# Rebalanced weight-split buffers, instruction order at the entry to the up-projection, and the residual adds of the down-projection

A Trainium2 kernel in Tile, reviewed for correctness before it was run.

## The reference

~~~python
import math
import jax, jax.numpy as jnp
from jax import lax
import numpy as np
D_MODEL = 1024
BATCH = 1
SEQ = 512
DEPTH = 1
HEAD_DIM = 64
SWA_HEADS = 8
SWA_KV_HEADS = 2
SWA_GROUP = SWA_HEADS // SWA_KV_HEADS
WINDOW = 128
DIFF_HEADS = 4
DIFF_VDIM = 2 * HEAD_DIM
BLOCK = 128
D_FF = 2816
CONV_WIDTH = 3
RMS_EPS = 1e-6
NEG_INF = -1e30
SWA_Q = SWA_HEADS * HEAD_DIM
SWA_KV = SWA_KV_HEADS * HEAD_DIM
DIFF_QK = DIFF_HEADS * 2 * HEAD_DIM
DIFF_V = DIFF_HEADS * DIFF_VDIM
IN_COLS = SWA_Q + 2 * SWA_KV + 2 * DIFF_QK + DIFF_V + 2 * D_MODEL
kernel_name = "hybrid_swa_sink_diffattn_alibi_convffn_adaln"
def _rmsnorm(x, g):
    xf = x.astype(jnp.float32)
    y = xf * lax.rsqrt(jnp.mean(xf * xf, axis=-1, keepdims=True) + RMS_EPS)
    return (y * g.astype(jnp.float32)).astype(x.dtype)
def _alibi_slopes(n):
    return jnp.array([2.0 ** (-8.0 * (i + 1) / n) for i in range(n)], dtype=jnp.float32)
def _sliding_window_attention(q, k, v, sinks, slopes):
    b, s, _, d = q.shape
    nb = s // BLOCK
    qb = q.reshape(b, nb, BLOCK, SWA_KV_HEADS, SWA_GROUP, d)
    def with_prev(t):
        tb = t.reshape(b, nb, BLOCK, SWA_KV_HEADS, d)
        prev = jnp.concatenate([jnp.zeros_like(tb[:, :1]), tb[:, :-1]], axis=1)
        return jnp.concatenate([prev, tb], axis=2)
    kb, vb = with_prev(k), with_prev(v)
    scores = jnp.einsum('bnqkgd,bnskd->bnkgqs', qb, kb).astype(jnp.float32) * (d ** -0.5)
    qi = jnp.arange(BLOCK)[:, None]
    kj = jnp.arange(2 * BLOCK)[None, :]
    delta = qi + BLOCK - kj
    key_pos = jnp.arange(nb)[:, None, None] * BLOCK - BLOCK + kj[None]
    valid = (delta >= 0) & (delta < WINDOW) & (key_pos >= 0)
    bias = -slopes[:, :, None, None] * delta.astype(jnp.float32)
    scores = jnp.where(valid[None, :, None, None], scores + bias, NEG_INF)
    sink = jnp.broadcast_to(sinks.astype(jnp.float32).reshape(SWA_KV_HEADS, SWA_GROUP, 1, 1),
                            scores.shape[:-1] + (1,))
    probs = jax.nn.softmax(jnp.concatenate([scores, sink], axis=-1), axis=-1)[..., :-1]
    out = jnp.einsum('bnkgqs,bnskd->bnqkgd', probs.astype(v.dtype), vb)
    return out.reshape(b, s, SWA_HEADS * d)
def _diff_attention(q, k, v, lam, lam_init, subln_g, slopes):
    b, s = q.shape[:2]
    nb = s // BLOCK
    qb = jnp.moveaxis(q.reshape(b, nb, BLOCK, DIFF_HEADS, 2, HEAD_DIM), 1, 0)
    key_pos = jnp.arange(s)
    scale = HEAD_DIM ** -0.5
    def block_fn(args):
        qblk, n = args
        scores = jnp.einsum('bqhmd,bshmd->bhmqs', qblk, k).astype(jnp.float32) * scale
        q_pos = n * BLOCK + jnp.arange(BLOCK)
        delta = q_pos[:, None] - key_pos[None, :]
        scores = scores - slopes[:, None, None, None] * delta.astype(jnp.float32)
        scores = jnp.where(delta >= 0, scores, NEG_INF)
        p = jax.nn.softmax(scores, axis=-1)
        a = p[:, :, 0] - lam * p[:, :, 1]
        return jnp.einsum('bhqs,bshe->bqhe', a.astype(v.dtype), v)
    out = lax.map(block_fn, (qb, jnp.arange(nb)))
    out = jnp.moveaxis(out, 0, 1).reshape(b, s, DIFF_HEADS, DIFF_VDIM)
    out = _rmsnorm(out, subln_g) * (1.0 - lam_init)
    return out.reshape(b, s, DIFF_V)
def _conv_ffn(h, w_up, conv_w, conv_b, w_down):
    u = h @ w_up
    a, g = jnp.split(u, 2, axis=-1)
    s = a.shape[1]
    ap = jnp.pad(a, ((0, 0), (CONV_WIDTH - 1, 0), (0, 0)))
    a = ap[:, 0:s] * conv_w[0] + ap[:, 1:s + 1] * conv_w[1] + ap[:, 2:s + 2] * conv_w[2] + conv_b
    return (jax.nn.gelu(a, approximate=False) * g) @ w_down
def setup_inputs(seed: int = 0) -> dict:
    key = jax.random.key(seed)
    ks = jax.random.split(key, 20)
    nrm = lambda k, shape, s: jax.random.normal(k, shape, jnp.float32) * s
    D = D_MODEL
    return {
        "x": nrm(ks[0], (BATCH, SEQ, D), 1.0),
        "c": nrm(ks[1], (BATCH, D), 1.0),
        "w_ada": nrm(ks[2], (DEPTH, D, 6 * D), 0.5 * D ** -0.5),
        "b_ada": nrm(ks[3], (DEPTH, 6 * D), 0.02),
        "norm1_g": 1.0 + nrm(ks[4], (DEPTH, D), 0.02),
        "w_in": nrm(ks[5], (DEPTH, D, IN_COLS), D ** -0.5),
        "swa_sinks": nrm(ks[6], (DEPTH, SWA_HEADS), 1.0),
        "diff_lambda": nrm(ks[7], (DEPTH, 4, HEAD_DIM), 0.1),
        "diff_subln_g": 1.0 + nrm(ks[8], (DEPTH, DIFF_VDIM), 0.02),
        "w_branch_swa": nrm(ks[9], (DEPTH, SWA_Q, D), SWA_Q ** -0.5),
        "w_branch_diff": nrm(ks[10], (DEPTH, DIFF_V, D), DIFF_V ** -0.5),
        "w_out": nrm(ks[11], (DEPTH, D, D), D ** -0.5),
        "norm2_g": 1.0 + nrm(ks[12], (DEPTH, D), 0.02),
        "w_up": nrm(ks[13], (DEPTH, D, 2 * D_FF), D ** -0.5),
        "conv_w": nrm(ks[14], (DEPTH, CONV_WIDTH, D_FF), CONV_WIDTH ** -0.5),
        "conv_b": nrm(ks[15], (DEPTH, D_FF), 0.02),
        "w_down": nrm(ks[16], (DEPTH, D_FF, D), D_FF ** -0.5),
        "final_g": 1.0 + nrm(ks[17], (D,), 0.02),
    }
def reference(x, c, w_ada, b_ada, norm1_g, w_in, swa_sinks, diff_lambda, diff_subln_g,
              w_branch_swa, w_branch_diff, w_out, norm2_g, w_up, conv_w, conv_b, w_down, final_g):
    b, s, _ = x.shape
    sizes = [SWA_Q, SWA_KV, SWA_KV, DIFF_QK, DIFF_QK, DIFF_V, D_MODEL, D_MODEL]
    points = [int(p) for p in np.cumsum(sizes)[:-1]]
    slopes_swa = _alibi_slopes(SWA_HEADS).reshape(SWA_KV_HEADS, SWA_GROUP)
    slopes_diff = _alibi_slopes(DIFF_HEADS)
    cs = jax.nn.silu(c)
    for l in range(DEPTH):
        mod = cs @ w_ada[l] + b_ada[l]
        shift1, scale1, gate1, shift2, scale2, gate2 = [m[:, None, :] for m in jnp.split(mod, 6, axis=-1)]
        h = _rmsnorm(x, norm1_g[l]) * (1.0 + scale1) + shift1
        proj = h @ w_in[l]
        qa, ka, va, qd, kd, vd, ga, gd = jnp.split(proj, points, axis=-1)
        out_a = _sliding_window_attention(
            qa.reshape(b, s, SWA_HEADS, HEAD_DIM),
            ka.reshape(b, s, SWA_KV_HEADS, HEAD_DIM),
            va.reshape(b, s, SWA_KV_HEADS, HEAD_DIM),
            swa_sinks[l], slopes_swa)
        lam_init = 0.8 - 0.6 * math.exp(-0.3 * l)
        lp = diff_lambda[l].astype(jnp.float32)
        lam = jnp.exp(jnp.sum(lp[0] * lp[1])) - jnp.exp(jnp.sum(lp[2] * lp[3])) + lam_init
        out_d = _diff_attention(
            qd.reshape(b, s, DIFF_HEADS, 2, HEAD_DIM),
            kd.reshape(b, s, DIFF_HEADS, 2, HEAD_DIM),
            vd.reshape(b, s, DIFF_HEADS, DIFF_VDIM),
            lam, lam_init, diff_subln_g[l], slopes_diff)
        merged = (jax.nn.sigmoid(ga) * (out_a @ w_branch_swa[l])
                  + jax.nn.sigmoid(gd) * (out_d @ w_branch_diff[l]))
        x = x + gate1 * (merged @ w_out[l])
        h2 = _rmsnorm(x, norm2_g[l]) * (1.0 + scale2) + shift2
        x = x + gate2 * _conv_ffn(h2, w_up[l], conv_w[l], conv_b[l], w_down[l])
    return _rmsnorm(x, final_g)
_drawn_inputs = setup_inputs
def setup_inputs(seed=0):
    import zlib
    import numpy as np
    out = dict(_drawn_inputs(seed))
    spreads = {}
    factors = {'norm1_g': 8.0,
     'swa_sinks': 100.505,
     'diff_lambda': 3.973,
     'diff_subln_g': 27.309,
     'norm2_g': 8.0,
     'conv_b': 22.233,
     'final_g': 24.826}
    for name, (base, spread) in spreads.items():
        noise = np.random.default_rng([zlib.crc32(name.encode()), seed]).standard_normal(out[name].shape)
        drawn = base * np.exp(spread * noise) if base else spread * noise
        out[name] = __import__('jax').numpy.asarray(drawn.astype(out[name].dtype))
    for name, factor in factors.items():
        out[name] = (out[name] * factor).astype(out[name].dtype)
    return out
~~~

## The kernel before

This version passed the check below.

Parts that the change does not touch are left out, as marked.

~~~python
from contextlib import ExitStack
import concourse.bass as bass
import concourse.tile as tile
from concourse import mybir
from concourse.masks import make_identity
from concourse._compat import with_exitstack
F32 = mybir.dt.float32
F32R = mybir.dt.float32r
AF = mybir.ActivationFunctionType
ALU = mybir.AluOpType
PSUM = bass.MemoryType.PSUM
P = 128
D = 1024
S = 512
KT = D // P
NT = S // P
DFF = 2816
FT = DFF // P
EPS = 1e-6
NEG = -1e30
LAM_INIT = 0.2
SWA_PAIRS = 4
DIFF_HEADS = 4
WB = 4
HP = 100000
ST = 6
ADA_EVERY = 7
ADA_EASY = 20
ADA_START = 16
G1_AT = 12
STAT_LAG = 10
NORM_LAG = 16
SWA_FILL = (0, 3, 6, 2, 2, 2, 2, 3)
DIFF_FILL = (3, 2, 4, 2)
NCOL = 161
TILE_QA, TILE_QD, TILE_KD, TILE_GA, TILE_GD = -2, 2, 6, 10, 18
@with_exitstack
def kernel_body(
    ctx: ExitStack,
    tc: tile.TileContext,
    x: bass.AP,
# ... lines 42 to 56 left out
):
# ... lines 58 to 60 left out
    def pool(name, bufs=1, space=None, stack=ctx):
        kw = {} if space is None else {"space": space}
        return stack.enter_context(tc.tile_pool(name=name, bufs=bufs, reuse_waits="tile", **kw))
    cpool = pool("const")
    big = pool("big")
    wp = pool("w")
    ps = pool("ps", space=PSUM)
    def bank(tag, bufs, shape, name, dt=F32):
        return ps.tile(shape, dt, tag=tag, bufs=bufs, name=name)
# ... lines 70 to 77 left out
    def raw_tile(shape, name):
        return wp.tile(shape, F32, tag="raw", bufs=4, name=name)
    def split_pair(raw, shape, name):
        hi = wp.tile(shape, F32R, tag="whi", bufs=WB, name=name + "_h")
        lo = wp.tile(shape, F32R, tag="wlo", bufs=WB, name=name + "_l")
# ... lines 83 to 85 left out
        nc.scalar.copy(hi, src)
        nc.vector.tensor_sub(lo, src, hi.bitcast(F32))
    def mm3(o, lh, ll, rh, rl, start, stop):
        nc.tensor.matmul(o, lh, rh, start=start, stop=False)
        nc.tensor.matmul(o, lh, rl, start=False, stop=False)
        nc.tensor.matmul(o, ll, rh, start=False, stop=stop)
    def mm3_rows(groups):
        for a, b, start, stop in ((0, 0, True, False), (0, 1, False, False), (1, 0, False, True)):
            for o, lhs, rhs in groups:
                nc.tensor.matmul(o, lhs[a], rhs[b], start=start, stop=stop)
    ident = cpool.tile([P, P], F32, name="ident")
    make_identity(nc, ident)
    ones = cpool.tile([P, P], F32, name="ones")
    nc.gpsimd.memset(ones, 1.0)
    warm = cpool.tile([P, 1], F32, name="warm")
    nc.vector.memset(warm, 0.0)
    nc.scalar.activation(warm, warm, AF.Exp)
    mhalf = cpool.tile([P, 4], F32, name="mhalf")
    nc.gpsimd.memset(mhalf, -0.5)
    cols = cpool.tile([P, NCOL], F32, name="cols")
    nc.scalar.dma_start(cols, columns)
    ccol, bsh, bsc1 = cols[:, 0:8], cols[:, 8:16], cols[:, 16:24]
    blate, n1g, n2g = cols[:, 24:56], cols[:, 56:64], cols[:, 64:72]
    cv, sublnc = cols[:, 72:160], cols[:, 160:161]
    sink = cpool.tile([P, 8], F32, name="sink")
    lamv = cpool.tile([P, 4, 64], F32, name="lamv")
    def rstd_start(ssq, n, d, wpool, plus=None):
        ms = wpool.tile([P, n], F32, tag="rs_a", bufs=3, name="ms")
        if plus is None:
            nc.vector.tensor_scalar(ms, ssq, 1.0 / d, EPS, ALU.mult, ALU.add)
        else:
            nc.vector.scalar_tensor_tensor(ms, ssq, 1.0 / d, plus, ALU.mult, ALU.add)
        r0 = wpool.tile([P, n], F32, tag="rs_c", bufs=3, name="r0")
        nc.gpsimd.tensor_tensor(r0, ms, mhalf[:, :n], ALU.pow)
        return ms, r0
    def rstd_end(dst, ms, r0, n, wpool):
        t = wpool.tile([P, n], F32, tag="rs_b", bufs=3, name="rt")
# ... lines 123 to 128 left out
    def root_start(ssq, d, wpool, plus):
        r0 = wpool.tile([P, 1], F32, tag="rs_c", bufs=3, name="r0")
        nc.scalar.activation(r0, ssq, AF.Sqrt, bias=plus, scale=1.0 / d)
        ms = wpool.tile([P, 1], F32, tag="rs_a", bufs=3, name="ms")
# ... lines 133 to 141 left out
    def parts_of(n):
        a = big.tile([P, 6, S], F32R, tag=f"h{n}A", name=f"hT{n}A")
        b = big.tile([P, 2, S], F32R, tag=f"h{n}B", name=f"hT{n}B")
# ... lines 145 to 148 left out
    xT = big.tile([P, KT // 2, 2 * S], F32, tag="qa", name="xT")
    adaw, w0, wts = {}, {}, {}
    def load_ada(k):
        if k % 4 < 2:
            adaw[k] = big.tile([P, 2, D], F32, tag=("outh", "outl")[k % 4], name=f"adaw{k}")
        else:
            adaw[k] = pp.tile([P, 2, D], F32, tag="adaw", bufs=2, name=f"adaw{k}")
# ... lines 156 to 175 left out
    FEATURES = {0: 0, 5: 1, 1: 2, 2: 3}
    TOKENS = {3: 0, 4: 1, 6: 2, 7: 3}
    man = ExitStack()
    man.enter_context(tc.manual_schedule(engines={nc.vector.engine, nc.scalar.engine, nc.tensor.engine, nc.gpsimd.engine}))
    def keep_warm(n):
        for i in range(n):
            nc.tensor.matmul(acc[5][:, :P], ones, ones, start=True, stop=True)
    keep_warm(10)
    cs = cpool.tile([P, 8], F32, name="cs")
# ... lines 185 to 188 left out
    csb = big.tile([P, D], F32, tag="row", name="csb")
# ... lines 190 to 197 left out
    cb = cpool.tile([P, 8], F32, name="cb")
    nc.vector.tensor_mul(cb, bsc1, n1g)
    nc.vector.tensor_copy(csb[:, :S], acc[0])
    mods = {k: pp.tile([P, 16], F32, tag="mod", bufs=3, name=f"mod{k}") for k in range(KT)}
# ... lines 202 to 208 left out
    def split_hi(k):
        pl, nb = (wp, WB) if k % 2 == 0 else (pp, 2)
        wts[k] = [pl.tile([P, D], F32R, tag=g, bufs=nb, name=f"{g}0{k}") for g in ("whi", "wlo")]
        nc.scalar.copy(wts[k][0], w0[k])
    def split_lo(k):
        nc.vector.tensor_sub(wts[k][1], w0[k], wts[k][0].bitcast(F32))
    NB = P
# ... lines 216 to 229 left out
    sqs = [pp.tile([P, 2 * S], F32, tag="sq", bufs=4, name=f"sq{p}") for p in range(KT // 2)]
# ... lines 231 to 239 left out
    rst = pp.tile([P, NT], F32, name="rst")
# ... lines 241 to 245 left out
    rstb = pp.tile([P, S], F32, name="rstb")
    hfs, tiles = {}, {}
    ALL = slice(0, S)
    def scale_x(k, sl=ALL):
        nc.vector.tensor_mul(x_of(k)[:, sl], x_of(k)[:, sl], (rstb if k else acc[7])[:, sl])
    def h_tile(k, which, sl=ALL):
        if k not in hfs:
            hfs[k] = pp.tile([P, S], F32, tag="hf", bufs=2, name=f"hf{k}")
# ... lines 254 to 278 left out
    keep_warm(4)
    for sl in (slice(0, S // 2), slice(S // 2, S)):
        scale_x(0, sl)
        h_tile(0, 0, sl)
# ... lines 283 to 302 left out
    qsc = cpool.tile([P, 4], F32, name="qsc")
    for i in range(4):
        nc.gpsimd.memset(qsc[0:64, i : i + 1], 2.0 ** (i - 2))
        nc.gpsimd.memset(qsc[64:128, i : i + 1], 2.0 ** (i + 2))
    dsw = cpool.tile([P, 256], F32, name="dsw")
    nc.gpsimd.iota(dsw, [[1, 256]], base=-128, channel_multiplier=-1, allow_small_or_imprecise_dtypes=True)
    nc.gpsimd.affine_select(dsw, dsw, [[-1, 256]], ALU.is_ge, NEG, base=128, channel_multiplier=1)
    nc.gpsimd.affine_select(dsw, dsw, [[1, 256]], ALU.is_gt, NEG, base=0, channel_multiplier=-1)
    ddf = cpool.tile([P, 512], F32, name="ddf")
    nc.gpsimd.iota(ddf, [[1, 512]], base=-384, channel_multiplier=-1, allow_small_or_imprecise_dtypes=True)
    nc.gpsimd.affine_select(ddf, ddf, [[-1, 512]], ALU.is_ge, NEG, base=384, channel_multiplier=1)
    va = big.tile([P, NT, P], F32, tag="kvB", name="va")
    man.close()
# ... lines 316 to 318 left out
    qa = big.tile([P, 4, 2, S], F32R, tag="qa", name="qa")
    ka = big.tile([P, 2, S], F32R, tag="kvA", name="ka")
    outa = [big.tile([P, 4, S], F32R, tag=f"out{g}", name=f"outa{g}") for g in "hl"]
# ... lines 322 to 332 left out
    vv = [big.tile([P, DIFF_HEADS, S], F32R, tag=f"vv{g}", name=f"vv{g}") for g in "hl"]
    vaT = big.tile([P, S], F32, tag="sq2", name="vaT")
# ... lines 335 to 348 left out
    with tc.issue_after(tiles[KT - 1, 0].ins):
        nsink = cpool.tile([P, 8], F32, name="nsink")
# ... lines 351 to 387 left out
    def after(n, fn):
        later.append([n, fn])
    def steps(o, wts, rhs, nk, k0=0, cl=slice(0, P)):
        wh, wl = wts
        for k in range(nk):
# ... lines 393 to 398 left out
    def swa_scores(i, n0):
        if n0 == 0:
            c = pairs[i] = Pair()
            c.mx, c.nm, c.lsum, c.es = (
                ap.tile([P, 2, NT], F32, tag=t, bufs=2, name=f"{t}{i}") for t in ("mx", "nm", "lsum", "es")
            )
            c.sb = [ap.tile([P, 2, P], F32, tag="st0", bufs=2, name=f"st{i}_0")]
            c.sb += [ap.tile([P, 2, 256], F32, tag="st", bufs=ST, name=f"st{i}_{n}") for n in range(1, NT)]
# ... lines 407 to 409 left out
        for n in (n0, n0 + 1):
            w = P if n == 0 else 2 * P
            k0 = max(0, n - 1) * P
            qs, ks = slice(n * P, (n + 1) * P), slice(k0, k0 + w)
            mm3_rows([
                (
# ... lines 416 to 448 left out
    def swa_transpose(i, j):
        c = pairs[i]
        pt = ap.tile([P, 1024], F32, tag=("aTh", "aTl")[j], bufs=2, name=f"pT{i}_{j}")
# ... lines 452 to 461 left out
    def swa_values(i):
        o = vbank(f"oa{i}")
        for kb in (0, 2, 1, 3):
            w = P if kb == 3 else 2 * P
            for j in range(2):
                hd = slice(64 * j, 64 * j + 64)
                nc.tensor.matmul(
                    o[hd, kb * P : kb * P + w], va[:, kb, hd], pairs[i].pT[j][:, kb * 256 : kb * 256 + w],
# ... lines 470 to 479 left out
    def add_head(h):
        def q(wts):
            t = heads[h] = ap.tile([P, 4, S], F32R, tag="qk", bufs=2, name=f"qk{h}")
# ... lines 483 to 492 left out
    AW = 384
    def diff_scores(*ss):
# ... lines 495 to 511 left out
        for s, sps, w in ops:
            h, n = divmod(s, NT)
            mx = ap.tile([P, 2], F32, tag="dmx", bufs=3, name=f"dmx{h}_{n}")
            pm = []
            for m in range(2):
                st = ap.tile([P, w], F32, tag="st", bufs=ST, name=f"sd{h}_{n}_{m}")
# ... lines 518 to 523 left out
    def diff_softmax(s):
        with tc.high_priority(offset=HP):
# ... lines 526 to 528 left out
            lsum = ap.tile([P, 2], F32, tag="dls", bufs=3, name=f"dls{h}_{n}")
# ... lines 530 to 539 left out
    def diff_transpose(s):
        h, n = divmod(s, NT)
        if n == 0:
            aTs[h] = [ap.tile([P, 1664], F32R, tag=g, bufs=2, name=f"{g}{h}") for g in ("aTh", "aTl")]
# ... lines 544 to 549 left out
    def diff_values(h):
        aTh, aTl = aTs[h]
        o = vbank(f"od{h}")
        for k in range(NT):
            q0 = k * P
            mm3(
                o[:, q0:], vv[0][:, h, k * P : (k + 1) * P], vv[1][:, h, k * P : (k + 1) * P],
                aTh[:, k * AW + q0 : k * AW + 512], aTl[:, k * AW + q0 : k * AW + 512],
                k == 0, k == NT - 1,
            )
        sq = big.tile([P, S], F32, tag="sq2", name=f"sq{h}")
        of = big.tile([P, S], F32, tag=("kvA", "kvB")[h % 2], name=f"of{h}")
        nc.scalar.activation(sq, o, AF.Square)
        nc.scalar.activation(of, o, AF.Copy, scale=sublnc)
        def stats():
# ... lines 565 to 567 left out
            rs = ap.tile([P, NT], F32, tag="drs", bufs=2, name=f"drs{h}")
# ... lines 569 to 577 left out
    late_mod = cpool.tile([P, 32], F32, name="late_mod")
# ... lines 579 to 586 left out
    def add_gate_a(j):
# ... lines 588 to 601 left out
        def branch(wts):
            o = fbank(f"pA{j}")
            rhs = [[outa[b][:, k] for k in range(4)] for b in range(2)]
            yield from steps(o, wts, rhs, 4, cl=slice(j % 2 * P, j % 2 * P + P))
            nc.vector.scalar_tensor_tensor(ta[:, j], ta[:, j], 1.0, o, ALU.add, ALU.mult)
        units.append((lambda: load_tile(TILE_GA + j, f"wga{j}"), gate))
# ... lines 608 to 621 left out
    with tc.issue_after(pairs[0].last.ins):
        swa_softmax(0)
        lp = cpool.tile([P, 2, 64], F32, name="lp")
        ls = cpool.tile([P, 2], F32, name="ls")
        nlam = cpool.tile([P, 1], F32, name="nlam")
# ... lines 627 to 652 left out
    ta = big.tile([P, KT, S], F32, tag="qa", name="ta")
# ... lines 654 to 686 left out
    at.close()
    bp = pool("mlp")
    def gpart(i, shape, name, dt=F32):
        if i < 2:
            return big.tile(shape, dt, tag=("vvh", "vvl")[i], name=name)
        return bp.tile(shape, dt, tag=f"gT{i}", name=name)
    mg = [[bp.tile([P, 2, S], F32R, tag="gx", bufs=5, name=f"mg{i}{b}") for b in "hl"] for i in range(2)]
    mg += [[bp.tile([P, 2, S], F32R, tag="gx", bufs=5, name="mg2h"), bp.tile([P, 2, S], F32R, tag="y", name="mg2l")]]
    mg += [[bp.tile([P, 2, S], F32R, tag="fgb", name="mg3h"), gpart(5, [P, 2, S], "mg3l", F32R)]]
# ... lines 696 to 718 left out
    def add_merge(j):
# ... lines 720 to 728 left out
        def branch(wts):
            o = sbank(f"pB{j}")
            rhs = [[vv[b][:, k] for k in range(4)] for b in range(2)]
            yield from steps(o, wts, rhs, 4, cl=slice(j % 2 * P, j % 2 * P + P))
            td = tds[j]
            nc.vector.scalar_tensor_tensor(td, td, 1.0, o, ALU.add, ALU.mult)
# ... lines 735 to 750 left out
    def brow(dst, src):
        nc.gpsimd.dma_start(dst, src.partition_broadcast(P))
    TAIL = 3
    xnp = [gpart(i, [P, 2, D], f"xn{i}") for i in range(2)]
# ... lines 755 to 757 left out
    g2row = big.tile([P, D], F32, tag="row", name="g2row")
    spread_rows(g2row, g2c, "pg2")
    g2b = [g2row[:, hf * S : (hf + 1) * S] for hf in range(2)]
    x1 = big.tile([P, NT, D], F32, tag="qa", name="x1")
# ... lines 762 to 775 left out
    def tok_proj(acc, lh, ll, wts, nk, done, half_done=None):
        def step(k, t, hfs=(0, 1)):
# ... lines 778 to 780 left out
            for hf in hfs:
                sl = slice(hf * S, (hf + 1) * S)
                nc.tensor.matmul(acc[t][hf], a, wh[:, sl], start=k == 0, stop=False)
                nc.tensor.matmul(acc[t][hf], a, wl[:, sl], start=False, stop=False)
            for hf in hfs:
                sl = slice(hf * S, (hf + 1) * S)
                nc.tensor.matmul(acc[t][hf], b, wh[:, sl], start=False, stop=k == nk - 1)
        for k in range(nk - TAIL):
# ... lines 789 to 797 left out
    bh = big.tile([P, 3, 4, 256], F32R, tag="hhA", name="bh")
    bl = big.tile([P, 3, 4, 256], F32R, tag="hlA", name="bl")
# ... lines 800 to 802 left out
    def add_and_stat(acc, dst, x, wpool, name):
        ss = []
        for hf in range(2):
            sl = slice(hf * S, (hf + 1) * S)
            nc.vector.tensor_add(dst[:, sl], x[:, sl], acc[hf])
            sq = wpool.tile([P, S], F32, tag="sq2", bufs=1, name=f"sq{name}{hf}")
            s1 = wpool.tile([P, 1], F32, tag="ss2", bufs=8, name=f"ss{name}{hf}")
# ... lines 810 to 813 left out
        rs = wpool.tile([P, 1], F32, tag="rs2", bufs=4, name=f"rs{name}")
        rstd_m2(rs, ss[1], 1, D, wpool, plus=ss[0])
        return rs
    NPR, H = FT // 2, S // 2
# ... lines 818 to 821 left out
    early_w = [
        big.tile([P, 2, 4, 256], F32R, tag=g, name=f"early{i}") for i, g in enumerate(("kvA", "kvB", "outh", "outl"))
    ]
    W, R = {}, {}
    def load_raw(dst, blocks):
        nc.sync.dma_start(dst, upblock(*blocks[0]))
        for blk in blocks[1:]:
            nc.gpsimd.dma_start(dst, upblock(*blk), accum_op=ALU.add)
        return dst
    def gx4(name):
        return bp.tile([P, 4, 256], F32, tag="gx", bufs=5, name=name)
# ... lines 833 to 840 left out
    SRC = dict(p1="a11", m5="s1", m6="s1", p2="a12", m7="s3", p3="s1", p4="a22")
    def sum_w(J, name):
        src = R[J, SRC[name]]
        nc.vector.tensor_add(src, src, R[J, "a11" if name == "m6" else "a12"])
    def cast_w(J, name):
        W[J, name] = [
            wp.tile([P, 4, 256], F32R, tag=g, bufs=WB, name=f"{name}_{J}_{g}") for g in ("whi", "wlo")
        ]
        nc.scalar.copy(W[J, name][0], R[J, SRC[name]])
    def low_w(J, name):
        hi, lo = W[J, name]
        nc.vector.tensor_sub(lo, R[J, SRC[name]], hi.bitcast(F32))
    def prep(J, name, dst=None):
        if dst is not None:
            split(dst[0], dst[1], R[J, SRC[name]])
            W[J, name] = dst
            return
        if name in ("m6", "p3"):
            sum_w(J, name)
        cast_w(J, name)
        low_w(J, name)
    load_a(0, 0)
    load_a(0, 1)
    load_a(1, 0)
    load_a(1, 1)
    st = gpart(3, [P, 2, 4, 256], "s1_t1")
    t1n = st[:, 1]
    R[0, "s1"] = load_raw(st[:, 0], [(0, 1, 0), (0, 1, 1)])
    for i, name in enumerate(("p1", "p2")):
        prep(0, name, (early_w[i][:, 0], early_w[i][:, 1]))
        W[1, name] = early_w[2 + i][:, 0], early_w[2 + i][:, 1]
    tt = [
        big.tile([P, 2, 4, 256], F32R, tag=g, name=f"t{i + 1}") for i, g in enumerate(("kvA", "kvB", "outh", "outl"))
    ]
    b11, b21 = (big.tile([P, 4, 256], F32, tag=f"h{g}B", name=f"braw{n}") for g, n in (("h", "11"), ("l", "21")))
    bU0 = [fbank("up0"), fbank("up1")]
    bX = [sbank("up2"), sbank("up3")]
    bU1 = [sbank("up4"), vbank("up5")]
    bV = []
    T = dict(
        p1=(bh[:, 0], bl[:, 0]), p2=(bh[:, 1], bl[:, 1]), p3=(bh[:, 2], bl[:, 2]),
        m5=(tt[0][:, 0], tt[0][:, 1]), m6=(tt[1][:, 0], tt[1][:, 1]), m7=(tt[2][:, 0], tt[2][:, 1]),
        p4=(tt[3][:, 0], tt[3][:, 1]),
    )
    def psum(J, name):
        if name in ("m5", "p3"):
            b, h = bV, J % 2
        elif name == "p2":
            b, h = bX, J % 2
# ... lines 890 to 893 left out
    def mul_slot(J, name, us=(0, 1)):
# ... lines 895 to 897 left out
        for u in us:
            cu = slice(u * P, (u + 1) * P)
            for k in range(4):
                for x, (w, b) in enumerate(((wh, bh_), (wh, bl_), (wl, bh_))):
                    nc.tensor.matmul(
                        o[u], w[:, k, cu], b[:, k], start=name in ("p1", "m5", "p2") and k == 0 and x == 0,
                        stop=k == 3 and x == 2, skip_group_check=True,
                    )
# ... lines 906 to 918 left out
    def behind(J, name):
        o = [] if name == "c22" else psum(J, name)
        g2 = g22[:, J % 2] if name in ("m5", "m7", "c22") else None
        if name == "p1":
            av[J] = big.tile([P, 2, S], F32, tag=("hhB", "hlB")[J % 2], name=f"a{J}")
        a = av[J]
        lo, hi = slice(0, H), slice(H, S)
        for u in range(2):
            cc = grow(2 * J + u)
            if name == "p1":
                nc.scalar.copy(a[:, u, lo], o[u])
            elif name == "m5":
                nc.scalar.copy(g2[:, u], o[u])
            elif name == "m6":
                nc.scalar.copy(a[:, u, hi], o[u])
            elif name == "p2":
# ... lines 935 to 945 left out
    def out_step(t, k, hfs=(0, 1)):
        wh, wl = wo[k]
        a, b = (m[k][:, t * P : (t + 1) * P] for m in (mgh, mgl))
        for hf in hfs:
            sl = slice(hf * S, (hf + 1) * S)
            nc.tensor.matmul(oacc[t][hf], a, wh[:, sl], start=k == 0, stop=False)
            nc.tensor.matmul(oacc[t][hf], a, wl[:, sl], start=False, stop=False)
        for hf in hfs:
            sl = slice(hf * S, (hf + 1) * S)
            nc.tensor.matmul(oacc[t][hf], b, wh[:, sl], start=False, stop=k == KT - 1)
    ssq, r2, xns = {}, {}, {}
    def add_x(t, hf):
        sl = slice(hf * S, (hf + 1) * S)
        nc.vector.tensor_add(x1[:, t, sl], x1[:, t, sl], oacc[t][hf])
    def square2(t, hfs=(0, 1)):
        for hf in hfs:
            sq = big.tile([P, S], F32, tag="sq2", name=f"sqo{t}{hf}")
            ssq[t, hf] = bp.tile([P, 1], F32, tag="ss2", bufs=8, name=f"sso{t}{hf}")
# ... lines 964 to 966 left out
    def norm_a(t):
        r2[t] = root_start(ssq[t, 1], D, bp, ssq[t, 0])
    def norm_b(t):
        rs = bp.tile([P, 1], F32, tag="rs2", bufs=4, name=f"rso{t}")
        root_end(rs, *r2[t], bp)
        xns[t] = xnp[t // 2][:, t % 2]
        return rs
# ... lines 974 to 992 left out
    def ks(g):
        return slice(2 * (g % 2), 2 * (g % 2) + 2)
    def early(g, part):
        src = (b11, b21)[g // 2][:, ks(g)]
# ... lines 997 to 1003 left out
        else:
            nc.vector.tensor_sub(lo, src, hi.bitcast(F32))
    def hi_t(i, src, q=slice(0, 4)):
        nc.scalar.copy(tt[i][:, 0, q], src[:, q])
    def lo_t(i, src, q=slice(0, 4)):
        nc.vector.tensor_sub(tt[i][:, 1, q], src[:, q], tt[i][:, 0, q].bitcast(F32))
    for k in range(KT - TAIL):
        for t in range(NT):
            out_step(t, k)
    last = range(KT - TAIL, KT)
    man = ExitStack()
    man.enter_context(tc.manual_schedule(engines={nc.vector.engine, nc.scalar.engine, nc.tensor.engine, nc.gpsimd.engine}))
    V, q0, q1 = nc.vector, ks(0), ks(1)
    def hi_early(i):
        nc.scalar.copy(W[1, f"p{i}"][0], R[1, f"a1{i}"])
    def lo_early(i, q):
        hi, lo = W[1, f"p{i}"]
        V.tensor_sub(lo[:, q], R[1, f"a1{i}"][:, q], hi[:, q].bitcast(F32))
    hi_early(1)
    lo_early(1, slice(0, 4))
    cast_w(0, "m5")
    low_w(0, "m5")
    hi_early(2)
    for k in last:
        out_step(0, k)
    add_x(0, 0)
    add_x(0, 1)
    square2(0)
    lo_early(2, q0)
    norm_a(0)
    lo_early(2, q1)
    norm_c(0, norm_b(0))
    for k in last:
        out_step(1, k)
    add_x(1, 0)
    add_x(1, 1)
    square2(1)
    sum_w(0, "m6")
    norm_a(1)
    norm_c(1, norm_b(1))
    for k in last:
        out_step(2, k)
    add_x(2, 0)
    add_x(2, 1)
    out_step(3, last[0], (0,))
    tps = {g: turn2(0, g) for g in (0, 1)}
    for k in last[1:]:
        out_step(3, k, (0,))
    for k in last:
        out_step(3, k, (1,))
    square2(2, (0,))
    early(0, "act")
    square2(2, (1,))
    early(0, "vec")
    early(1, "vec")
    early(0, "hi")
    early(1, "act")
    early(1, "hi")
    norm_a(2)
    early(0, "lo")
    add_x(3, 0)
    early(1, "lo")
    square2(3, (0,))
    add_x(3, 1)
    square2(3, (1,))
    for g in (2, 3):
        tps[g] = turn2(0, g)
    mul_slot(0, "p1")
    early(2, "vec")
    norm_a(3)
    early(3, "vec")
    for g in (2, 3):
        early(g, "act")
        early(g, "hi")
    norm_halves(2, norm_b(2))
    rs_last = norm_b(3)
    norm_halves(3, rs_last)
    early(2, "lo")
# ... lines 1082 to 1091 left out
    gT4 = [g.rearrange("p (q a) s -> p q a s", a=2) for g in gT]
    def grow(j):
        return gT[j // 4][:, j % 4]
    fgb = bp.tile([P, D], F32, tag="fgb", name="fgbr")
    pairs2 = bp.tile([P, 2 * S], F32, tag="y", name="pairs2")
    g22 = pairs2.rearrange("p (b u n) -> p b u n", b=2, u=2)
    tps = {g: turn2(2, g) for g in (0, 1)}
    mul_slot(0, "p2", (0,))
    for g in (0, 1):
        for kk in range(2):
            mod_one(b12[:, ks(g)], tps[g], g, kk)
    for g in (2, 3):
        tps[g] = turn2(2, g)
    mul_slot(0, "p2", (1,))
    mul_slot(1, "p1", (1,))
    mul_slot(1, "p2")
    bV += [tbank("up6"), tbank("up7")]
    for q in (q0, q1):
        V.tensor_sub(t1n[:, q], b11[:, q], b12[:, q])
    hi_t(0, t1n, q0)
    for kk in range(2):
        mod_one(b22[:, q0], tps[2], 2, kk)
    hi_t(0, t1n, q1)
    for kk in range(2):
        mod_one(b22[:, q1], tps[3], 3, kk)
    cast_w(0, "m6")
    lo_t(0, t1n, q0)
    lo_t(0, t1n, q1)
    mul_slot(0, "m5")
    for q in (q0, q1):
        V.scalar_tensor_tensor(t1n[:, q], t1n[:, q], -1.0, b22[:, q], ALU.mult, ALU.subtract)
        hi_t(1, t1n, q)
    behind(0, "p1")
    nc.scalar.copy(bh[:, 2], b22)
    nc.scalar.activation(warm, rs_last, AF.Gelu, scale=0.0)
    low_w(0, "m6")
    lo_t(1, t1n, q0)
    lo_t(1, t1n, q1)
    mul_slot(0, "m6")
    sum_w(0, "p3")
    cast_w(0, "p3")
    V.tensor_sub(bl[:, 2], b22, bh[:, 2].bitcast(F32))
    behind(0, "m5")
    V.tensor_sub(b12, b22, b12)
    hi_t(2, b12)
    low_w(0, "p3")
    mul_slot(0, "p3")
    V.scalar_tensor_tensor(b21, t1n, -1.0, b21, ALU.mult, ALU.subtract)
    cast_w(0, "m7")
    lo_t(2, b12)
    behind(0, "m6")
    hi_t(3, b21)
    low_w(0, "m7")
    mul_slot(0, "m7")
    lo_t(3, b21)
    cast_w(1, "m5")
    low_w(1, "m5")
    behind(0, "p3")
    mul_slot(1, "m5")
    cast_w(0, "p4")
    sum_w(1, "m6")
    low_w(0, "p4")
    behind(0, "p2")
    behind(0, "m7")
    mul_slot(0, "p4")
    behind(1, "p1")
    cast_w(1, "m6")
    conv_bias(0, 0)
    low_w(1, "m6")
    mul_slot(1, "m6")
    behind(1, "m5")
    sum_w(1, "p3")
    conv_bias(0, 1)
    conv_taps(0, 0)
    cast_w(1, "p3")
    low_w(1, "p3")
    behind(1, "m6")
    cast_w(1, "m7")
    conv_taps(0, 1)
    mul_slot(1, "p3")
    low_w(1, "m7")
    conv_gelu(0, 0)
    conv_gelu(0, 1)
    mul_slot(1, "m7")
    load_a(2, 0)
    cast_w(2, "p1")
    behind(0, "c22")
    low_w(2, "p1")
    behind(0, "p4")
    behind(1, "p2")
    mul_slot(2, "p1")
    behind(1, "p3")
    cast_w(1, "p4")
    load_s1(2)
    load_a(2, 1)
    load_s3(2)
    load_a22(2)
    cast_w(2, "m5")
    low_w(1, "p4")
    behind(1, "m7")
    conv_bias(1, 0)
    conv_bias(1, 1)
    low_w(2, "m5")
    mul_slot(1, "p4")
    sum_w(2, "m6")
    conv_taps(1, 0)
    cast_w(2, "m6")
    low_w(2, "m6")
    behind(2, "p1")
    cast_w(2, "p2")
    low_w(2, "p2")
    conv_gelu(1, 0)
    conv_taps(1, 1)
# ... lines 1205 to 1207 left out
    man.close()
    slots = [(J, n) for J in range(2, NPR) for n in ("p1", "m5", "m6", "p2", "m7", "p3", "p4")][1:]
    ahead = [x for x in slots if x not in W]
    loads = []
    for J in range(3, NPR):
        loads += [(J, lambda J=J, f=f: f(J)) for f in (lambda J: load_a(J, 0), load_s1, lambda J: load_a(J, 1), load_s3, load_a22)]
    for x in range(2):
        prep(*ahead.pop(0))
    rows_at = (44,)
    for i, (J, name) in enumerate(slots):
        if i == 20:
            late = ExitStack()
            late.enter_context(tc.manual_schedule(engines={nc.vector.engine, nc.gpsimd.engine}))
        if i in rows_at:
            late = ExitStack()
# ... lines 1223 to 1237 left out
        if ahead:
            prep(*ahead.pop(0))
    root_table(grow(FT - 1)[:, 0:1])
    grp = [(p, min(p + 2, NPR)) for p in range(0, NPR, 2)]
    wd4 = wdown.rearrange("(q a p) n -> p q a n", a=2, p=P)
    dX, dZ, dY, dW = eight("dc")
    cbuf = [big.tile([P, 2048], F32, tag=g, name=f"chain_{g}") for g in ("kvA", "kvB", "outh", "outl")]
# ... lines 1245 to 1248 left out
    s2 = big.tile([P, NPR, H], F32, tag="hhA", name="s2")
    s4 = big.tile([P, NPR, H], F32, tag="hlA", name="s4")
    second = {g: big.tile([P, 2, S], F32, tag=t, name=f"b22_{g}") for g, t in enumerate(("hhB", "hlB"))}
    m1 = pairs2.rearrange("p (t n) -> p t n", n=S)
    e = cbuf[1][:, 1024:2048].rearrange("p (t n) -> p t n", n=S)
    e2 = cbuf[3][:, 1024:2048].rearrange("p (t n) -> p t n", n=S)
    def wblock(g, a, hf):
        return wd4[:, grp[g][0] : grp[g][1], a, hf * S : (hf + 1) * S]
# ... lines 1257 to 1275 left out
    def add_s4(g):
        sl = slice(*grp[g])
        nc.vector.tensor_sub(s4[:, sl], s2[:, sl], ablock(g, 1, 0))
    def add_s3(g):
        nc.vector.tensor_sub(ablock(g, 0, 1), s2[:, slice(*grp[g])], ablock(g, 1, 1))
    passes = [
        ("m1", dX, chained, lambda g: ablock(g, 0, 0), (0, 1), add_s2),
        ("m5", dZ, chained, lambda g: ablock(g, 0, 1), (1, 1), add_s4),
        ("m6", dY, chained, lambda g: s2[:, slice(*grp[g])], (1, 0), add_s3),
        ("p2", dX, streamed, lambda g: ablock(g, 1, 0), None, None),
        ("p3", dZ, seconds, lambda g: s4[:, slice(*grp[g])], (0, 1), None),
        ("m7", dW, thirds, lambda g: ablock(g, 0, 1), None, None),
        ("p4", dW, chained, lambda g: ablock(g, 1, 1), None, None),
    ]
    first = {"m1", "m5", "m6", "m7"}
    parts = {}
    def square(t, hf):
        sq = big.tile([P, S], F32, tag="sq2", name=f"sqd{t}{hf}")
        s1 = bp.tile([P, 1], F32, tag="ss2", bufs=8, name=f"ssd{t}{hf}")
        nc.scalar.activation(sq, x1[:, t, hf * S : (hf + 1) * S], AF.Square, accum_out=s1)
        parts[t, hf] = s1
    def stat_start(t):
        a, b = parts[t, 0], parts[t, 1]
        nc.vector.tensor_scalar(a, a, 1.0 / D, EPS, ALU.mult, ALU.add)
        parts[t] = root_start(b, D, bp, a)
    def stat_end(t):
        rs = bp.tile([P, 1], F32, tag="rs2", bufs=4, name=f"rsd{t}")
        root_end(rs, *parts[t], bp)
        return rs
    def res(t, hf):
        return x1[:, t, hf * S : (hf + 1) * S]
    def gate(hf):
        return g2b[hf]
    def after_pass(name):
        V = nc.vector
        two = range(2)
        if name == "m1":
            for u in two:
                nc.scalar.copy(m1[:, u], dX[u])
        elif name == "m6":
            for u in two:
                yield lambda u=u: V.tensor_sub(e[:, u], dY[u], m1[:, u])
            for u in two:
                yield lambda u=u: V.tensor_sub(e2[:, u], e[:, u], dZ[u])
            for u in two:
                yield lambda u=u: V.tensor_mul(m1[:, u], e[:, u], gate(0))
            for u in two:
                yield lambda u=u: V.tensor_sub(res(2 + u, 0), res(2 + u, 0), m1[:, u])
        elif name == "m7":
            for u in two:
                yield lambda u=u: V.tensor_sub(e2[:, u], e2[:, u], dW[u])
            for u in two:
                yield lambda u=u: V.tensor_mul(e2[:, u], e2[:, u], gate(1))
            for u in two:
                def add(u=u):
                    nc.gpsimd.dma_start(res(2 + u, 1), e2[:, u], accum_op=ALU.add)
                    square(2 + u, 1)
                yield add
            for u in two:
                def gain(u=u):
                    stat_start(u)
                    V.tensor_mul(e2[:, u], res(2 + u, 1), fgb[:, S:])
                yield gain
            for u in two:
                def row(u=u):
                    nc.scalar.activation(x1[:, u], x1[:, u], AF.Copy, scale=stat_end(u))
                    nc.sync.dma_start(od[u * P : (u + 1) * P, :], x1[:, u])
                yield row
        elif name == "p3":
            for u in two:
                yield lambda u=u: V.tensor_sub(e[:, u], e[:, u], dZ[u])
            for u in two:
                yield lambda u=u: V.tensor_mul(e[:, u], e[:, u], gate(1))
            for u in two:
                def add(u=u):
                    nc.gpsimd.dma_start(res(u, 1), e[:, u], accum_op=ALU.add)
                    square(u, 1)
                yield add
            for u in two:
                yield lambda u=u: V.tensor_mul(res(u, 1), res(u, 1), fgb[:, S:])
        elif name == "p2":
            for u in two:
                yield lambda u=u: V.tensor_mul(m1[:, u], dX[u], gate(0))
            for u in two:
                def add(u=u):
                    nc.gpsimd.dma_start(res(u, 0), m1[:, u], accum_op=ALU.add)
                    square(u, 0)
                yield add
            for u in two:
                yield lambda u=u: V.tensor_mul(res(u, 0), res(u, 0), fgb[:, :S])
    def last_mul(u, src, sl=slice(0, S)):
        nc.vector.tensor_mul(m1[:, u, sl], src[:, sl], gate(0)[:, sl])
    def last_add(u, sl=slice(0, S)):
        nc.vector.tensor_add(res(2 + u, 0)[:, sl], res(2 + u, 0)[:, sl], m1[:, u, sl])
    def last_square(u, sl=slice(0, S)):
        sq = big.tile([P, S], F32, tag="sq2", name=f"sqe{u}_{sl.start}")
        s1 = bp.tile([P, 1], F32, tag="ss2", bufs=8, name=f"sse{u}_{sl.start}")
        nc.scalar.activation(sq[:, sl], res(2 + u, 0)[:, sl], AF.Square, accum_out=s1)
        return s1
    def last_gain(u, sl=slice(0, S)):
        nc.vector.tensor_mul(m1[:, u, sl], res(2 + u, 0)[:, sl], fgb[:, sl])
    def partial(s1, plus=EPS):
        nc.vector.tensor_scalar(s1, s1, 1.0 / D, plus, ALU.mult, ALU.add)
        return s1
    def last_scale(u, rs):
        nc.vector.tensor_scalar_mul(res(2 + u, 0), m1[:, u], rs)
        nc.sync.dma_start(od[(2 + u) * P : (3 + u) * P, :S], res(2 + u, 0))
    def last_scale2(u, rs, q):
        nc.scalar.activation(res(2 + u, 1), e2[:, u], AF.Copy, scale=rs)
        q.dma_start(od[(2 + u) * P : (3 + u) * P, S:], res(2 + u, 1))
    def last_rows(todo):
        man = ExitStack()
        man.enter_context(
            tc.manual_schedule(engines={nc.vector.engine, nc.scalar.engine, nc.tensor.engine, nc.gpsimd.engine})
        )
        c0, c1 = slice(0, H), slice(H, S)
        part = [partial(parts[2 + u, 1]) for u in range(2)]
        for g in todo:
# ... lines 1394 to 1401 left out
        last_mul(1, dW[1])
        r0 = root_start(s0, D, bp, part[0])
        rs0 = bp.tile([P, 1], F32, tag="rs2", bufs=4, name="rse0")
        root_end(rs0, *r0, bp)
        last_add(1)
        last_scale2(0, rs0, nc.sync)
        s1 = last_square(1, c0)
        nc.vector.scalar_tensor_tensor(res(2, 0), res(2, 0), rs0, fgb[:, :S], ALU.mult, ALU.mult)
        nc.sync.dma_start(od[2 * P : 3 * P, :S], res(2, 0))
        last_mul(1, dY[1], c1)
        last_add(1, c1)
        s2 = last_square(1, c1)
        partial(s1, part[1])
        last_gain(1)
        r1 = root_start(s2, D, bp, s1)
        rs1 = bp.tile([P, 1], F32, tag="rs2", bufs=4, name="rse1")
        root_end(rs1, *r1, bp)
        last_scale(1, rs1)
        last_scale2(1, rs1, nc.scalar)
        man.close()
    ops = {}
    def prepare(i, g):
# ... lines 1424 to 1426 left out
        wh = wp.tile([P, n, S], F32R, tag="whi", bufs=WB, name=f"{name}wh{g}")
        wl = wp.tile([P, n, S], F32R, tag="wlo", bufs=WB, name=f"{name}wl{g}")
        ax = bp.tile([P, 2, n, H], F32R, tag="gx", bufs=5, name=f"{name}a{g}")
# ... lines 1430 to 1432 left out
        if add is not None:
            nc.gpsimd.dma_start(w, wblock(g, *add), accum_op=ALU.add)
        if extra is not None:
            extra(g)
        ops[i, g] = ah, al, wh, wl
    def multiply(i, g, u, sl=slice(0, S), o=None, fresh=False):
        name, bank2 = passes[i][:2]
        ah, al, wh, wl = ops[i, g]
        n = grp[g][1] - grp[g][0]
        cu = slice(u * P, (u + 1) * P)
        for q in range(n):
            first_mm = (name in first and g == 0 or fresh) and q == 0
# ... lines 1445 to 1450 left out
    NG = len(grp)
    HOLD = 3
    EACH = {3: (0, 2, 2, 2, 1, 1), 4: (0, 0, 1, 1, 2, 2), 5: (0, 0, 2, 2, 2, 2), 6: (0, 0, 2, 2, 3, 3)}
# ... lines 1454 to 1472 left out
_INS = [
# ... lines 1474 to 1476 left out
_OUTS = [((1, 512, 1024), "float32")]
def kernel(**inputs):
# ... lines 1479 to 1500 left out
    for name in _INS:
        a = _np.ascontiguousarray(laid[name])
        arrays[f"in_{name}_dram"] = a
        args.append(nc.dram_tensor(f"in_{name}_dram", a.shape, mybir.dt.from_np(a.dtype), kind="ExternalInput").ap())
    for i, (shape, dtype) in enumerate(_OUTS):
        dt = mybir.dt.from_np(_np.dtype(dtype))
        args.append(nc.dram_tensor(f"out_{i}_dram", shape, dt, kind="ExternalOutput").ap())
# ... lines 1508 to 1512 left out
~~~

## The change

The change cuts the shared `whi`/`wlo` rings from four slots to three and spends the freed space on a dedicated pair, `m5w`, so that the first `m5` weights are split before the hand-ordered section begins. The split of the second pair's `p1`/`p2` weights is spread out so that Vector and Scalar reach the norm statistics of the output projection sooner. A small Pool copy, `hold`, keeps later Pool work behind the third row block's statistics. In the down-projection, residual accumulation moves from accumulating DMAs to Vector adds.

~~~diff
--- before.py
+++ after.py
@@ -20,9 +20,9 @@
 NEG = -1e30
 LAM_INIT = 0.2
 SWA_PAIRS = 4
 DIFF_HEADS = 4
-WB = 4
+WB = 3
 HP = 100000
 ST = 6
 ADA_EVERY = 7
 ADA_EASY = 20
@@ -99,8 +99,9 @@
     nc.gpsimd.memset(ones, 1.0)
     warm = cpool.tile([P, 1], F32, name="warm")
     nc.vector.memset(warm, 0.0)
     nc.scalar.activation(warm, warm, AF.Exp)
+    hold = cpool.tile([P, 1], F32, name="hold")
     mhalf = cpool.tile([P, 4], F32, name="mhalf")
     nc.gpsimd.memset(mhalf, -0.5)
     cols = cpool.tile([P, NCOL], F32, name="cols")
     nc.scalar.dma_start(cols, columns)
@@ -868,8 +869,11 @@
     R[0, "s1"] = load_raw(st[:, 0], [(0, 1, 0), (0, 1, 1)])
     for i, name in enumerate(("p1", "p2")):
         prep(0, name, (early_w[i][:, 0], early_w[i][:, 1]))
         W[1, name] = early_w[2 + i][:, 0], early_w[2 + i][:, 1]
+    m5w = bp.tile([P, 2, 4, 256], F32R, tag="m5w", name="m5w")
+    prep(0, "m5", (m5w[:, 0], m5w[:, 1]))
+    sum_w(0, "m6")
     tt = [
         big.tile([P, 2, 4, 256], F32R, tag=g, name=f"t{i + 1}") for i, g in enumerate(("kvA", "kvB", "outh", "outl"))
     ]
     b11, b21 = (big.tile([P, 4, 256], F32, tag=f"h{g}B", name=f"braw{n}") for g, n in (("h", "11"), ("l", "21")))
@@ -1020,26 +1024,21 @@
         hi, lo = W[1, f"p{i}"]
         V.tensor_sub(lo[:, q], R[1, f"a1{i}"][:, q], hi[:, q].bitcast(F32))
     hi_early(1)
     lo_early(1, slice(0, 4))
-    cast_w(0, "m5")
-    low_w(0, "m5")
-    hi_early(2)
     for k in last:
         out_step(0, k)
     add_x(0, 0)
     add_x(0, 1)
     square2(0)
-    lo_early(2, q0)
+    hi_early(2)
     norm_a(0)
-    lo_early(2, q1)
     norm_c(0, norm_b(0))
     for k in last:
         out_step(1, k)
     add_x(1, 0)
     add_x(1, 1)
     square2(1)
-    sum_w(0, "m6")
     norm_a(1)
     norm_c(1, norm_b(1))
     for k in last:
         out_step(2, k)
@@ -1060,8 +1059,9 @@
     early(1, "act")
     early(1, "hi")
     norm_a(2)
     early(0, "lo")
+    nc.gpsimd.tensor_copy(hold, r2[2][0])
     add_x(3, 0)
     early(1, "lo")
     square2(3, (0,))
     add_x(3, 1)
@@ -1105,8 +1105,9 @@
     mul_slot(0, "p2", (1,))
     mul_slot(1, "p1", (1,))
     mul_slot(1, "p2")
     bV += [tbank("up6"), tbank("up7")]
+    lo_early(2, slice(0, 4))
     for q in (q0, q1):
         V.tensor_sub(t1n[:, q], b11[:, q], b12[:, q])
     hi_t(0, t1n, q0)
     for kk in range(2):
@@ -1327,9 +1328,9 @@
             for u in two:
                 yield lambda u=u: V.tensor_mul(e2[:, u], e2[:, u], gate(1))
             for u in two:
                 def add(u=u):
-                    nc.gpsimd.dma_start(res(2 + u, 1), e2[:, u], accum_op=ALU.add)
+                    V.tensor_add(res(2 + u, 1), res(2 + u, 1), e2[:, u])
                     square(2 + u, 1)
                 yield add
             for u in two:
                 def gain(u=u):
@@ -1347,9 +1348,9 @@
             for u in two:
                 yield lambda u=u: V.tensor_mul(e[:, u], e[:, u], gate(1))
             for u in two:
                 def add(u=u):
-                    nc.gpsimd.dma_start(res(u, 1), e[:, u], accum_op=ALU.add)
+                    V.tensor_add(res(u, 1), res(u, 1), e[:, u])
                     square(u, 1)
                 yield add
             for u in two:
                 yield lambda u=u: V.tensor_mul(res(u, 1), res(u, 1), fgb[:, S:])
@@ -1357,9 +1358,9 @@
             for u in two:
                 yield lambda u=u: V.tensor_mul(m1[:, u], dX[u], gate(0))
             for u in two:
                 def add(u=u):
-                    nc.gpsimd.dma_start(res(u, 0), m1[:, u], accum_op=ALU.add)
+                    V.tensor_add(res(u, 0), res(u, 0), m1[:, u])
                     square(u, 0)
                 yield add
             for u in two:
                 yield lambda u=u: V.tensor_mul(res(u, 0), res(u, 0), fgb[:, :S])
~~~

## The check

The check is the build for the chip, then a run in the instruction-level simulator with its race detector on. The run must end, and the outputs must be finite and agree with the reference within bounds. The ways it can end:

A. it passes
B. a data race: two accesses to the same memory (SBUF, PSUM or DRAM) that nothing orders, a PSUM bank conflict among them
C. a semaphore race: a wait that different increments can meet, or an increment or clear that is not ordered with a wait and can change what the wait sees
D. deadlock or hang: instructions wait on each other for ever, whether the build finds the cycle, the simulator stops, or the run times out
E. NaN or inf turns up in an output or on the way
F. wrong values: finite, but they differ from the reference by more than the check allows
G. a read of memory that was never written or still holds another tile's data, or an access out of bounds
H. the build refuses the kernel: no space, an operand or instruction that the hardware rules do not allow, or a check of the builder such as low-precision accumulation
I. the chip stops the program with an error

## The review, before the run

**Least trusted place: `lo_early(2, slice(0, 4))`.**
- `W[1, "p2"]` is `early_w[3][:, 0], early_w[3][:, 1]`. `hi_early(2)` writes the first half and `lo_early(2, …)` the second.
- Before the change, both `lo_early(2, q0)` and `lo_early(2, q1)` came near the top of the manual section.
- Now the only visible call follows `mul_slot(1, "p2")` and `bV += [...]`.
- `mul_slot` emits its matmuls when called. Its inner list is `((wh, bh_), (wh, bl_), (wl, bh_))`, so its third product reads `wl[:, k, cu]`. That gives two `u` times four `k`, or eight matmuls per call, that read the low half.
- Tile derives dependencies from trace order. The matmuls therefore find no producer for those bytes, and the later Vector subtraction only gets a write-after-read wait on them. Semaphores enforce this wrong order; they do not leave a race.
- The slot has tag `outl` and is 8 KiB per partition. Its earlier users include `adaw` and the low `outa`. `hi_early(2)` covers bytes 0–4095 only, so bytes 4096–8191 still hold the earlier tile's data.
- The simulator refuses such a read. On a chip, the low-order correction would be a leftover attention residual.

**Slots with `WB = 3`.**
- `TAIL = 3` keeps `wo[5..7]` live through `out_step(3, …)`, which is exactly three slots. The old `cast_w(0, "m5")` used the fourth, and `m5w` now replaces it.
- From `cast_w(0, "m6")` onward, each new cast needs the slot of the third cast before it. `cast_w(1, "m5")` follows `mul_slot(0, "m6")`, `cast_w(0, "p4")` follows `mul_slot(0, "p3")`, and `cast_w(1, "m6")` follows `mul_slot(0, "m7")`. `cast_w(2, "m6")` follows `mul_slot(2, "p1")`, and `cast_w(2, "p2")` follows `mul_slot(1, "p4")`. No cycle appears here.
- In the steady loop, the cast prepared at step i waits for the multiply at i+2. The accumulating PSUM chain `p1`, `m6`, `m7`, `p4` is spaced by two, so this works if `behind` runs in the same step as its multiply. Those lines are hidden, and Vector is manual for part of the loop, so some deadlock risk remains.
- At the start, `split_hi` puts k = 0, 2, 4, 6 on three slots. In k order, k = 5 already waits for k = 1 in its two-slot pool, so k = 6 adds no new wait. The call order is hidden.
- `HOLD = 3` suggests three live groups at the end, which fits three slots.

**Space.** Two rings lose 4 KiB each and `m5w` takes 8 KiB. `hold` adds only a small padded column.

**`m5w` and `sum_w(0, "m6")`.** The split reads `R[0, "s1"]` before `sum_w` adds `a11` in place, and Tile orders the two. The later `cast_w(0, "m6")` and `sum_w(0, "p3")` see the same values as before. Safe.

**`hold`.** `nc.gpsimd.tensor_copy(hold, r2[2][0])` reads SBUF after `norm_a(2)` and before the matching `norm_b(2)`. Its producers come earlier in trace order. Safe in the visible code.

**`hi_early(2)` and `tt[3]`.** The high half is still written before its multiply. `tt[3]` takes the `outl` slot only after `lo_early(2, …)` and the multiply, so no cycle arises.

**Vector residual adds.** `V.tensor_add(res(…), res(…), e[:, u])` and its siblings have matching [128, 512] fp32 SBUF operands. `square` follows each add and depends on it. Safe, with the same arithmetic.

**PSUM.** Banks and `start` flags are unchanged.

Chances: A 4%, B 1%, C 1%, D 9%, E 3%, F 5%, G 73%, H 3%, I 1%.

Forecast: G

## The result

The version read memory that it had not written, or went out of bounds.

~~~text
RuntimeError: Attempt to read data for sbuf tensor early3_2963 (id: 409) accessed memory that's potentially conflicting with
  - outal_572 (line 322, id: 86)
~~~

## The repair

A later version passed the same check. Against the failing version:

~~~diff
--- before.py
+++ after.py
@@ -1091,28 +1091,28 @@
     gT = [gpart(i, [P, min(4, FT - 4 * i), S], f"gT{i}") for i in range(6)]
     gT4 = [g.rearrange("p (q a) s -> p q a s", a=2) for g in gT]
     def grow(j):
         return gT[j // 4][:, j % 4]
     fgb = bp.tile([P, D], F32, tag="fgb", name="fgbr")
     pairs2 = bp.tile([P, 2 * S], F32, tag="y", name="pairs2")
     g22 = pairs2.rearrange("p (b u n) -> p b u n", b=2, u=2)
     tps = {g: turn2(2, g) for g in (0, 1)}
     mul_slot(0, "p2", (0,))
+    lo_early(2, slice(0, 4))
     for g in (0, 1):
         for kk in range(2):
             mod_one(b12[:, ks(g)], tps[g], g, kk)
     for g in (2, 3):
         tps[g] = turn2(2, g)
     mul_slot(0, "p2", (1,))
     mul_slot(1, "p1", (1,))
     mul_slot(1, "p2")
     bV += [tbank("up6"), tbank("up7")]
-    lo_early(2, slice(0, 4))
     for q in (q0, q1):
         V.tensor_sub(t1n[:, q], b11[:, q], b12[:, q])
     hi_t(0, t1n, q0)
     for kk in range(2):
         mod_one(b22[:, q0], tps[2], 2, kk)
     hi_t(0, t1n, q1)
     for kk in range(2):
         mod_one(b22[:, q1], tps[3], 3, kk)
     cast_w(0, "m6")
~~~

## Which parts matter

Each of these was run through the same check:

- only the part of the repair at lines 1100 to 1100 (from `for g in (0, 1):`) of the failing version: passed the check
- only the part of the repair at lines 1109 to 1109 (from `lo_early(2, slice(0, 4))`) of the failing version: read memory that it had not written, or went out of bounds, as before

## Why

**The fault.** `W[1, "p2"]` is the pair `early_w[3][:, 0], early_w[3][:, 1]`, and that tile is named `early3` and has tag `outl`. Its high half is written by `hi_early(2)`. In the lines shown, its low half is written only by `lo_early(2, …)`, through `V.tensor_sub(lo[:, q], R[1, f"a1{i}"][:, q], hi[:, q].bitcast(F32))`.

Before the change, `lo_early(2, q0)` and `lo_early(2, q1)` stood on either side of the first `norm_a(0)`, far ahead of any multiply with these weights. The change deleted both and put one full-width call further down:

- `mul_slot(1, "p2")`
- `bV += [tbank("up6"), tbank("up7")]`
- `lo_early(2, slice(0, 4))`

**Order of events.** `mul_slot` issues its matmuls at the call. Its list `((wh, bh_), (wh, bl_), (wl, bh_))` has three products, run for two `u` and four `k`. So `mul_slot(1, "p2")` issues 24 matmuls, of which 8 read the low half.

At that point in code order nothing has written the low half. Dependencies follow code order, so these matmuls get no wait on the subtraction. The subtraction comes later and can only be made to wait for the matmuls.

**The tool's message.** `early3` holds 2 × 4 × 256 four-byte elements per partition, which is 8192 bytes. `outa` in its low form, named `outal`, has the same tag and holds 4 × 512 four-byte elements, also 8192 bytes.

`hi_early(2)` takes the slot over and covers bytes 0 to 4095. Bytes 4096 to 8191 still belong to `outal`. The first matmul that reads `wl` touches them, and the message names that pair: a read of `early3_2963` that conflicts with `outal_572`.

`lo_early` itself reads only the high half of `early3`, which is written, so it cannot be the reader. The message does not print the reading instruction. The matmul is inferred from the lines shown.

**The repair.** It adds `lo_early(2, slice(0, 4))` directly after `mul_slot(0, "p2", (0,))` and removes the later call. The addition precedes `mul_slot(1, "p2")`, so the matmuls now have a producer and wait for it. This cures the fault, because the right low half is in place when it is read.

The runs of the parts agree:
- The added line alone passes. The late call then repeats the subtraction; no visible line changes its inputs in between, so it appears to rewrite the same values.
- Removing the late call alone fails as before, since then no visible line writes the low half at all. The removal is only tidying.

The rest of the change stays in the version that passed: `WB = 3`, `m5w`, the earlier `sum_w(0, "m6")`, `hold`, the later `hi_early(2)` and the three `V.tensor_add` lines. None of them causes this failure.

**What is not settled.** The runs do not show whether another place between `hi_early(2)` and `mul_slot(1, "p2")` would also pass. By the data dependency it should supply the right bytes, but the hand-ordered engines could stall elsewhere (not run).

## On a chip

It would also do harm on a chip: the order is fixed wrongly, so the matmuls would multiply what the slot held before, left from `outal`, in place of the low-order weight correction, giving finite but wrong sums without an error. This rests on the code's order of calls and the slot shared under tag `outl`; whether the deviation would exceed the check's bound is not shown.

## The review in hindsight

The review named the cause and the right letter. The deciding step was to compare the new position of the producer with its consumer: "Now the only visible call follows `mul_slot(1, "p2")`". It then showed from the `(wl, bh_)` entry that the low half really is read there.

Two further steps separated G from a race or wrong values. It saw that code order makes this a write-after-read wait, so "Semaphores enforce this wrong order; they do not leave a race". It also worked out that `hi_early(2)` covers only bytes 0 to 4095, and listed "the low `outa`" among the earlier users of the slot, which is the tile in the tool's message.

Its findings on `m5w`, `hold` and the Vector adds are borne out, since all of them remain in the version that passed. The deadlock risk it kept for `WB = 3` did not materialise in that version either. No real flaw appears in the argument that led to the forecast.

## What to carry to other kernels

When a producer is moved later in a hand-ordered section, find every consumer of what it writes and check that the new place still precedes the first one in code order. Dependencies taken from code order do not repair such a move: they make the late write wait for the early read. Where a tile has a high and a low half, check each half separately, because one write gives the whole tile its slot while the other half still holds the previous tile's bytes.
